# Two-layer trunk: gMLP, RWKV, cross-attention and feed-forward blocks

A Trainium2 kernel in Tile, and a series of changes to it. Each change is traced through the code, then its result is given.

The kernel runs a 1024-by-1024 activation through two layers, with weights split into high and low parts so that `mm3` forms each product from three TensorE matmuls into PSUM banks. ScalarE and VectorE evacuate the banks into rotating SBUF tiles, and scratch tensors in DRAM carry data between phases. Side work is written as generators on two queues; `tick` steps the head of each queue, so the order of ticks fixes the order in which the code issues reads and writes. The RWKV layer handles four batches (two halves of the sequence, four head pairs each) through `rwkv_prep`, `rwkv_solve`, `rwkv_merge`, `rwkv_chunks` and `rwkv_post`. Dependencies follow that code order, and a pool's `bufs`, unless a tile names its own, bounds how many tiles of one tag live at once.

## The inputs

The reference program's inputs, by name, type and shape:

~~~text
x: float32 [1, 1024, 1024]
mem: float32 [1, 256, 1024]
norm_gains: float32 [2, 6, 1024]
mem_norm_gains: float32 [2, 1024]
xa_wq: float32 [2, 1024, 1024]
xa_wkv: float32 [2, 1024, 2048]
xa_wo: float32 [2, 1024, 1024]
ffn_w_in: float32 [2, 1024, 5632]
ffn_w_out: float32 [2, 2816, 1024]
gm_w_in: float32 [1, 1024, 2048]
gm_b_in: float32 [1, 2048]
gm_ln_g: float32 [1, 1024]
gm_ln_b: float32 [1, 1024]
gm_w_s: float32 [1, 8, 128, 128]
gm_b_s: float32 [1, 8, 128]
gm_w_out: float32 [1, 1024, 1024]
rw_mix: float32 [1, 6, 1024]
rw_w_rkv: float32 [1, 3, 1024, 1024]
rw_w0: float32 [1, 1024]
rw_w1: float32 [1, 1024, 64]
rw_w2: float32 [1, 64, 1024]
rw_a0: float32 [1, 1024]
rw_a1: float32 [1, 1024, 64]
rw_a2: float32 [1, 64, 1024]
rw_g1: float32 [1, 1024, 160]
rw_g2: float32 [1, 160, 1024]
rw_k_k: float32 [1, 1024]
rw_k_a: float32 [1, 1024]
rw_r_k: float32 [1, 16, 64]
rw_ln_g: float32 [1, 1024]
rw_ln_b: float32 [1, 1024]
rw_w_o: float32 [1, 1024, 1024]
rw_v0: float32 [0, 1024]
rw_v1: float32 [0, 1024, 32]
rw_v2: float32 [0, 32, 1024]
~~~

## The kernel

This version passes the check below. Parts that the changes do not touch are left out, as marked.

~~~python
from contextlib import ExitStack
import concourse.bass as bass
import concourse.tile as tile
from concourse import mybir
from concourse.masks import make_identity
F32 = mybir.dt.float32
F32R = mybir.dt.float32r
BF16 = mybir.dt.bfloat16
AF = mybir.ActivationFunctionType
ALU = mybir.AluOpType
AX = mybir.AxisListType
PSUM = bass.MemoryType.PSUM
P = 128
S = 1024
D = 1024
KD = D // P
NT = S // P
D_FF = 2816
RMS_EPS = 1e-6
LN_EPS = 1e-5
class Trunk:
    def __init__(self, tc, ctx, I):
        self.tc, self.nc, self.I = tc, tc.nc, I
        nc = self.nc
        ep = ctx.enter_context
        self.const = ep(tc.tile_pool(name="const", bufs=1))
        self.sm = ep(tc.tile_pool(name="sm", bufs=20))
        self.ps = ep(tc.tile_pool(name="ps", bufs=8, space=PSUM))
        self.A = ep(tc.tile_pool(name="A", bufs=32))
        self.ident = self.const.tile([P, P], F32, name="ident")
        make_identity(nc, self.ident)
        self.junk = self.const.tile([P, 512], BF16, name="junk")
        self.ndram = 0
        self.fp32_in = False
        self.tasks = [[], []]
        self.open_main(3, 5, 4)
    def open_main(self, wr, wp, t4, side="right"):
        self.main = ExitStack()
        ep = self.main.enter_context
        self.wr = ep(self.tc.tile_pool(name="wr", bufs=wr, reuse_waits="tile", side=side))
        self.wp = ep(self.tc.tile_pool(name="wp", bufs=wp, reuse_waits="tile", side=side))
        self.t4 = ep(self.tc.tile_pool(name="t4", bufs=t4, reuse_waits="tile", side=side))
        self.gb = ep(self.tc.tile_pool(name="gb", bufs=2, reuse_waits="tile", side=side))
    def close_main(self):
        self.main.close()
    def later(self, task, q=0):
        self.tasks[q].append(task)
    def tick(self, n=1):
        for _ in range(n):
            for q in self.tasks:
                if q:
                    try:
                        next(q[0])
                    except StopIteration:
                        q.pop(0)
    def drain(self, q=None):
        while any(self.tasks) if q is None else self.tasks[q]:
            self.tick()
    def x(self, half):
        while half not in self.xT:
            assert any(self.tasks)
            self.tick()
        return self.xT[half]
    def order(self, n, lead):
        return [(m, 0) for m in range(lead)] + [(m, 1) for m in range(lead)] + [(m, h) for m in range(lead, n) for h in range(2)]
    def a32(self):
        return self.A.tile([P, D], F32, name="a", tag="a")
    def a32r(self):
        return self.A.tile([P, D], F32R, name="a", tag="a")
    def bank(self):
        return self.ps.tile([P, 512], F32, name="ps", tag="ps")
    def small(self, n=1):
        return self.sm.tile([P, n], F32, name="sm", tag="sm")
    def tmp(self):
        return self.t4.tile([P, D], F32, name="t4", tag="t4")
    def dram(self, shape, dtype=F32):
        self.ndram += 1
        return self.tc.dram_tile(shape, dtype, name=f"scr{self.ndram}")
    def split(self, hi, lo, src):
        self.nc.scalar.copy(hi, src)
        self.nc.vector.tensor_sub(lo, src, hi)
    def wsplit(self, dma_pairs):
        nc = self.nc
        raw = self.wr.tile([P, D], F32, name="wr", tag="wr")
        for dst, src in dma_pairs(raw):
            nc.sync.dma_start(dst, src)
        hi = self.wp.tile([P, D], F32R, name="wh", tag="wh")
        lo = self.wp.tile([P, D], F32R, name="wl", tag="wl")
        self.split(hi, lo, raw)
        return hi, lo
    def wcols(self, w, c0):
        def f(raw):
            return [(raw.rearrange("p (k c) -> p k c", k=KD),
                     w[:, c0:c0 + P].rearrange("(k p) c -> p k c", p=P))]
        hi, lo = self.wsplit(f)
        return hi.rearrange("p (k c) -> p k c", k=KD), lo.rearrange("p (k c) -> p k c", k=KD)
    def wrows(self, w, r0, c0=0):
        return self.wsplit(lambda raw: [(raw, w[r0:r0 + P, c0:c0 + D])])
    def mm3(self, out, ah, al, bh, bl, start, stop):
        nc = self.nc
        nc.tensor.matmul(out, lhsT=ah, rhs=bh, start=start, stop=False)
        nc.tensor.matmul(out, lhsT=ah, rhs=bl, start=False, stop=False)
        nc.tensor.matmul(out, lhsT=al, rhs=bh, start=False, stop=stop)
    def wrows2(self, w, r0, c0):
        def f(raw):
            return [(raw.rearrange("p (k c) -> p k c", k=2),
                     w[r0:r0 + 2 * P, c0:c0 + 512].rearrange("(k p) c -> p k c", p=P))]
        hi, lo = self.wsplit(f)
        return hi.rearrange("p (k c) -> p k c", k=2), lo.rearrange("p (k c) -> p k c", k=2)
    def proj_cols(self, w, xT, n=512, rate=1):
        ps = self.bank()
        wh, wl = w
        xh, xl = xT
        for k in range(KD):
            self.mm3(ps[:, :n], wh[:, k, :], wl[:, k, :], xh[k], xl[k], k == 0, k == KD - 1)
            if k % 4 == 3:
                self.tick(rate)
        return ps
    def rows_pass(self, xT, half, w, c0, evac, rate=1):
        xh, xl = xT
        for c in range(2):
            banks = [self.bank() for _ in range(4)]
            for kk in range(KD // 2):
                wh, wl = self.wrows2(w, kk * 2 * P, c0 + c * 512)
                for k2 in range(2):
                    k = 2 * kk + k2
                    for t in range(4):
                        ts_ = slice(t * P, (t + 1) * P)
                        self.mm3(banks[t], xh[k][:, ts_], xl[k][:, ts_], wh[:, k2, :], wl[:, k2, :], k == 0, k == KD - 1)
                    self.tick(rate)
            for t in range(4):
                evac(c, half * 4 + t, banks[t])
    def chunks(self):
        out = []
        for _ in range(2):
            tl = [self.a32r() for _ in range(KD // 2)]
            out.append([tl[k // 2][:, (k % 2) * 512:(k % 2) * 512 + 512] for k in range(KD)])
        return out
# ... lines 139 to 154 left out
    def gain_bc(self, row, g=None):
        if g is None:
            g = self.gb.tile([P, D], F32, name="gb", tag="gb")
        self.nc.sync.dma_start(g, row.partition_broadcast(P))
        return g
    def sumsq(self, ss, src):
        for c in range(2):
            self.nc.scalar.activation(self.junk, src[:, c * 512:c * 512 + 512], AF.Square, accum_out=ss[:, c:c + 1])
    def sums(self, n):
        s = self.small(2 * n)
        return s, s.rearrange("p (c n) -> p c n", c=2)
    def rstd2(self, s, n, scale, eps):
        self.nc.vector.tensor_add(s[:, 0:n], s[:, 0:n], s[:, n:2 * n])
        return self.rstd(s[:, 0:n], scale, eps)
# ... lines 169 to 206 left out
    def closer(self, gpost_row, xin, xout, gpre_row):
# ... lines 208 to 211 left out
        fp32_in = self.fp32_in
        def close(tiles, hs, s):
            n = len(tiles)
            xr = []
            for t in tiles:
                xr.append(self.tmp())
                nc.sync.dma_start(xr[-1], xin[t * P:(t + 1) * P, :])
            yield
            r = self.rstd2(s, n, 1.0 / D, RMS_EPS)
            yield
            s, s3 = self.sums(n)
            for i, t in enumerate(tiles):
                nc.vector.scalar_tensor_tensor(out=xr[i], in0=hs[i], scalar=r[:, i:i + 1], in1=xr[i], op0=ALU.mult, op1=ALU.add)
                nc.sync.dma_start(xout[t * P:(t + 1) * P, :], xr[i])
                if gpre is not None:
                    self.sumsq(s3[:, :, i], xr[i])
                yield
            if gpre is None:
                return
            r = self.rstd2(s, n, 1.0 / D, RMS_EPS)
            yield
            for i in range(n):
                nc.vector.scalar_tensor_tensor(out=hs[i], in0=xr[i], scalar=r[:, i:i + 1], in1=gpre, op0=ALU.mult, op1=ALU.mult)
            yield
            self.fp32_in = fp32_in
            yield from self.turn(tiles[0] // 4, hs)
        close.gpost, close.follow = gpost, gpre is not None
        return close
    def out_half(self, x, half, w, close, rate=1):
        nc = self.nc
        hs = []
        s, s3 = self.sums(4)
        def evac(c, t, ps):
            i = t % 4
            if c == 0:
                hs.append(self.a32())
            cs = slice(c * 512, c * 512 + 512)
            nc.scalar.activation(self.junk, ps, AF.Square, accum_out=s3[:, c:c + 1, i])
            nc.vector.tensor_mul(hs[i][:, cs], ps, close.gpost[:, cs])
        self.rows_pass(x, half, w, 0, evac, rate)
        return close(range(half * 4, half * 4 + 4), hs, s)
    def out_rows(self, xT, w, close, rate=1):
        task = self.out_half(xT(0), 0, w, close, rate)
        x = xT(1)
        self.later(task)
        self.later(self.out_half(x, 1, w, close, rate))
# ... lines 258 to 306 left out
    def params(self, parts):
# ... lines 308 to 316 left out
        out = self.const.tile([P, n], F32, name="pcol")
        nc.vector.tensor_copy(out, ps[:, :n])
        return out
    def gmlp(self, w_in, b_in, ln_b, w_s, b_s, w_out, bu, lng, between, mk_close):
        nc = self.nc
        E = {}
# ... lines 323 to 350 left out
        bv = self.gain_bc(b_in[D:])
        def gate(half, vs):
            if half == 0:
                E["mixed"] = [self.a32() for _ in range(KD)]
            mixed = E["mixed"]
            wth, wtl, q = E["w"]
            s = self.small(4)
            for i in range(4):
                nc.scalar.activation(vs[i], vs[i], AF.Gelu, accum_out=s[:, i:i + 1])
                yield
            nm = self.small(4)
            nc.vector.tensor_scalar_mul(nm, s, -1.0 / D)
            ss, ss3 = self.sums(4)
            for i in range(4):
                for c in range(2):
                    nc.scalar.activation(self.junk, vs[i][:, c * 512:c * 512 + 512], AF.Square, bias=nm[:, i:i + 1],
                                         accum_out=ss3[:, c:c + 1, i])
            yield
            r = self.rstd2(ss, 4, 1.0 / D, LN_EPS)
            yield
            for i in range(4):
                nc.vector.tensor_scalar(vs[i], vs[i], nm[:, i:i + 1], r[:, i:i + 1], op0=ALU.add, op1=ALU.mult)
                vh, vl = self.a32r(), self.a32r()
                self.split(vh, vl, vs[i])
                yield
                ts_ = slice((half * 4 + i) * P, (half * 4 + i + 1) * P)
                for j in range(2):
                    pm = self.bank()
                    for g4 in range(4):
                        gs = slice((4 * j + g4) * P, (4 * j + g4 + 1) * P)
                        self.mm3(pm[:, g4 * P:(g4 + 1) * P], vh[:, gs], vl[:, gs], wth[:, gs], wtl[:, gs], True, True)
                    for g4 in range(4):
                        g = 4 * j + g4
                        nc.vector.scalar_tensor_tensor(out=mixed[g][:, ts_], in0=pm[:, g4 * P:(g4 + 1) * P], scalar=lng[:, g:g + 1],
                                                       in1=q[:, g * P:(g + 1) * P], op0=ALU.mult, op1=ALU.add)
                    yield
            E[half] = True
        for half in range(2):
            vs = []
            def evac(c, t, ps):
                cs = slice(c * 512, c * 512 + 512)
                if c == 0:
                    vs.append(self.tmp())
                nc.vector.tensor_add(vs[t % 4][:, cs], ps, bv[:, cs])
# ... lines 395 to 448 left out
    def mem_kv(self, mem, wkv):
# ... lines 450 to 453 left out
        for h in range(4):
            kt = self.A.tile([P, 2, 512], F32R, name="a", tag="a")
# ... lines 456 to 469 left out
        for mt in range(2):
            vt = [self.A.tile([P, 4, 256], F32R, name="a", tag="a") for _ in range(2)]
# ... lines 472 to 562 left out
        def xT(half):
            if half == 1:
                self.drain()
            return oc[half]
        self.out_rows(xT, wo, mk_close(), 2)
    def rwkv_consts(self, pool):
        nc = self.nc
        self.mask = pool.tile([P, 2, 1, 64], F32, name="mask")
# ... lines 571 to 576 left out
        self.chunk_on = pool.tile([P, 512], BF16, name="chunk_on")
# ... lines 578 to 593 left out
    def shifted(self, out, half, i, C):
        xh, xl = [], []
        for kk in range(KD // 2):
            for x, y in zip((xh, xl), self.mixed(half, i, kk, C)):
                x += [y[:, :512], y[:, 512:]]
            yield
        out[half] = xh, xl
    def lora_in(self, w, c0, n, reps):
        m = reps * n
        def f(raw):
            v = raw[:, 0:KD * m].rearrange("p (k c) -> p k c", k=KD)
            return [(v[:, :, r * n:r * n + n], w[:, c0:c0 + n].rearrange("(k p) c -> p k c", p=P)) for r in range(reps)]
        nc = self.nc
        raw = self.wr.tile([P, D], F32, name="wr", tag="wr")
        for dst, src in f(raw):
            nc.sync.dma_start(dst, src)
        hi = self.wp.tile([P, D], F32R, name="wh", tag="wh")
        lo = self.wp.tile([P, D], F32R, name="wl", tag="wl")
        self.split(hi[:, :KD * m], lo[:, :KD * m], raw[:, :KD * m])
        return [x[:, :KD * m].rearrange("p (k c) -> p k c", k=KD) for x in (hi, lo)]
    def lora_stack(self, w, r0, n):
        nc = self.nc
        raw = self.wr.tile([P, D], F32, name="wr", tag="wr")
        for r in range(2):
            nc.sync.dma_start(raw[r * n:r * n + n, :], w[r0:r0 + n, :])
        st = self.a32r()
        nc.scalar.copy(st[0:2 * n, :], raw[0:2 * n, :])
        nc.vector.tensor_sub(st[n:2 * n, :], raw[n:2 * n, :], st[n:2 * n, :])
        return st
    def lora_mid(self, half, i, C, parts):
# ... lines 624 to 636 left out
        for ps, (w, n, reps, func, hi, lo) in zip(banks, parts):
            m = reps * n
            t = self.tmp()
            if func is None:
                nc.scalar.copy(t[0:m, 0:512], ps[0:m, :])
            else:
                nc.scalar.activation(t[0:m, 0:512], ps[0:m, :], func)
            nc.scalar.copy(hi[0:m, sl], t[0:m, 0:512])
            nc.vector.tensor_sub(lo[0:n, sl], t[0:n, 0:512], hi[0:n, sl])
            yield
    def rwkv_keys(self, W, C, d, half, x):
        nc = self.nc
        sl = slice(half * 512, half * 512 + 512)
        ssb = self.bank()
        for m in range(KD):
            w = self.wcols(W["rkv"][1], m * P)
            kt = self.tmp()
            ps = self.proj_cols(w, x)
            nc.scalar.copy(kt[:, :512], ps)
            nc.scalar.activation(kt[:, 512:], ps, AF.Square, scale=C["k_k"][:, m:m + 1])
            for t in range(4):
                nc.tensor.matmul(ssb[:, t * 16 + 2 * m:t * 16 + 2 * m + 2], lhsT=kt[:, 512 + t * P:512 + (t + 1) * P], rhs=self.sel, start=True, stop=True)
            nc.sync.dma_start(d["k"][m, :, sl], kt[:, :512])
        self.later(self.rwkv_norms(ssb, d["rn"][:, sl]))
    def rwkv_norms(self, ssb, rn):
        nc = self.nc
# ... lines 663 to 670 left out
        yield
        ps = self.bank()
        for t in range(4):
            nc.tensor.transpose(ps[0:16, t * P:(t + 1) * P], v[:, t * 16:(t + 1) * 16], self.ident)
        t = self.tmp()
        nc.scalar.copy(t[0:16, :512], ps[0:16, :])
        nc.sync.dma_start(rn, t[0:16, :512])
        yield
    def rwkv_cols(self, w, d, half, x, rate=1):
        nc = self.nc
        for m in range(KD):
            rt = self.tmp()[:, :512]
            ps = self.proj_cols(self.wcols(w, m * P), x, rate=rate)
            nc.scalar.copy(rt, ps)
            nc.sync.dma_start(d[m, :, half * 512:half * 512 + 512], rt)
    def rwkv_rows(self, w, d, half, x):
        nc = self.nc
        vs = []
        def evac(c, t, ps):
            if c == 0:
                vs.append(self.tmp())
            v = vs[t % 4]
            nc.scalar.copy(v[:, c * 512:c * 512 + 512], ps)
            if c == 1:
                nc.sync.dma_start(d[t * P:(t + 1) * P, :], v)
        self.rows_pass(x, half, w, 0, evac)
    def rwkv_project(self, W, C, filler, before_last, D_):
        nc = self.nc
        d = {n: self.dram([KD, P, S]) for n in ("k", "r", "sig", "kkn", "km", "b", "g", "z")}
        d["v"] = self.dram([S, D])
        d["rn"] = self.dram([16, S])
        D_.append(d)
        self.sel = self.const.tile([P, 2], F32, name="sel")
        nc.gpsimd.memset(self.sel, 0.0)
        nc.gpsimd.memset(self.sel[0:64, 0:1], 1.0)
        nc.gpsimd.memset(self.sel[64:128, 1:2], 1.0)
        def lora(i, w1, w2, func, out):
            w = self.lora_in(W[w1], 0, 64, 2)
            th, tl = self.a32r(), self.a32r()
            for half in range(2):
                yield from self.lora_mid(half, i, C, [(w, 64, 2, func, th, tl)])
            st = self.lora_stack(W[w2], 0, 64)
            for m in range(KD):
                ms = slice(m * P, (m + 1) * P)
                for half in range(2):
                    sl = slice(half * 512, half * 512 + 512)
                    ps = self.bank()
                    nc.tensor.matmul(ps, lhsT=st[:, ms], rhs=th[:, sl], start=True, stop=False)
                    nc.tensor.matmul(ps, lhsT=st[0:64, ms], rhs=tl[0:64, sl], start=False, stop=True)
                    out(m, sl, ps)
                yield
        def decay(m, sl, ps):
            o = self.tmp()[:, :512]
            nc.scalar.activation(o, ps, AF.Sigmoid, bias=C["w0"][:, m:m + 1])
            nc.sync.dma_start(d["sig"][m, :, sl], o)
        def rate(m, sl, ps):
            kk, ab = [self.a32().rearrange("p (i t) -> p i t", i=2) for _ in range(2)]
            k, kkn, b, km = kk[:, 0], kk[:, 1], ab[:, 0], ab[:, 1]
            nc.sync.dma_start(k, d["k"][m, :, sl])
            for h in range(2):
# ... lines 731 to 739 left out
        G = {}
        def gate():
            wA = self.lora_in(W["g1"], 0, P, 1)
            wB = self.lora_in(W["g1"], P, 32, 2)
            gt = G["t"] = [self.a32r() for _ in range(4)]
            for half in range(2):
                yield from self.lora_mid(half, 5, C, [(wA, P, 1, AF.Sigmoid, gt[0], gt[1]), (wB, 32, 2, AF.Sigmoid, gt[2], gt[3])])
        xs = [{}, {}, {}]
        units = [(j, half) for j in range(3) for half in range(2)]
        mixes = (1, 2, 0)
        others = {0: lora(3, "w1", "w2", AF.Tanh, decay), 2: lora(4, "a1", "a2", None, rate), 3: gate()}
        def first():
            while 0 not in self.xT:
                yield
            yield from self.shifted(xs[0], 0, 1, C)
        self.later(first(), 1)
        filler()
        for u, (j, half) in enumerate(units):
            if u + 1 < len(units):
                j2, h2 = units[u + 1]
                self.later(self.shifted(xs[j2], h2, mixes[j2], C))
            if u in others:
                self.later(others[u], 1)
            while half not in xs[j]:
                self.tick()
            x = xs[j].pop(half)
            if u == 5:
                self.drain()
                self.hF = None
                before_last()
            if j == 0:
                self.rwkv_keys(W, C, d, half, x)
            elif j == 1:
                self.rwkv_rows(W["rkv"][2], d["v"], half, x)
            else:
                self.rwkv_cols(W["rkv"][0], d["r"], half, x, 3 if u == 5 else 1)
        def gate_out():
            gh, gl, gh2, gl2 = G["t"]
            g2h, g2l = self.wrows(W["g2"], 0)
            st = self.lora_stack(W["g2"], P, 32)
            for m in range(KD):
                ms = slice(m * P, (m + 1) * P)
                o = self.tmp()
                for half in range(2):
                    sl = slice(half * 512, half * 512 + 512)
                    ps = self.bank()
                    self.mm3(ps, g2h[:, ms], g2l[:, ms], gh[:, sl], gl[:, sl], True, False)
                    nc.tensor.matmul(ps, lhsT=st[0:64, ms], rhs=gh2[0:64, sl], start=False, stop=False)
                    nc.tensor.matmul(ps, lhsT=st[0:32, ms], rhs=gl2[0:32, sl], start=False, stop=True)
                    nc.scalar.copy(o[:, sl], ps)
                nc.sync.dma_start(d["g"][m], o)
                self.tick(2)
        return d, gate_out
    def rwkv_prep(self, R, B, pi, p, half, d, C):
        nc = self.nc
        T = B["T"][pi] = {}
        sl = slice(half * 512, half * 512 + 512)
        ck = lambda x: x.rearrange("p (c t) -> p c t", t=64)
        tt = lambda: R["tt"].tile([P, 512], F32, name="tt", tag="tt")
        ld = {}
        for n in ("sig", "kkn", "b", "km", "r"):
            ld[n] = R["ld"].tile([P, 512], F32, name="ld", tag="ld")
# ... lines 802 to 805 left out
        mid = self.small(8)
        nc.vector.tensor_copy(mid, ck(L)[:, :, 31])
        nc.vector.tensor_tensor(out=ck(L), in0=ck(L), in1=mid.rearrange("p (c o) -> p c o", o=1).broadcast_to([P, 8, 64]), op=ALU.subtract)
        kdec = 0.6065306597126334
        e0, em = self.small(8), self.small(8)
# ... lines 811 to 816 left out
        T["D"] = R["D"].tile([P, 9], F32, name="D", tag="D")
        nc.vector.tensor_mul(T["D"][:, 0:7], ck(ee)[:, 0:7, 63], em[:, 1:8])
        nc.vector.tensor_copy(T["D"][:, 7:8], ck(ee)[:, 7, 63:64])
        nc.vector.tensor_copy(T["D"][:, 8:9], em[:, 0:1])
        AR = T["AR"] = self.A.tile([P, 8, 2, 64], F32, name="ar", tag="a")
        trans = lambda shape: R["bk"].tile(shape, F32, name="bk", tag="bk") if "bk" in R else self.A.tile(shape, F32, name="bk", tag="a")
        BK = trans([P, 8, 2, 64])
# ... lines 824 to 833 left out
        T["bo"] = R["D"].tile([P, 8], F32, name="bo", tag="bo")
        nc.scalar.copy(T["bo"], pb[:, 0:8])
        GA = trans([P, 2, 8, 64])
        T["GR"] = self.A.tile([P, 2, 8, 64], F32, name="gr", tag="a")
        T["BT"] = self.A.tile([P, 8, P], F32, name="bt", tag="a")
# ... lines 839 to 855 left out
        for bl in range(2):
            s = slice(bl * 32, bl * 32 + 32)
            nc.sync.dma_start(B["D1"][bl, pi].rearrange("h c i t -> i (h c) t"), ga[s, :, s])
        nc.sync.dma_start(B["D4"][pi].rearrange("i h c t -> i (h c) t"), ga[0:32, :, 32:64])
        UV = T["UV"] = self.A.tile([P, 8, 2, 64], F32, name="uv", tag="a")
        nc.sync.dma_start(UV[64:128].rearrange("i c h v -> i c (h v)"),
                          d["v"][half * 512:half * 512 + 512, p * P:(p + 1) * P].rearrange("(c i) n -> i c n", i=64))
        for q in range(2):
            ps = self.bank()
            for c in range(4):
                for h in range(2):
                    o = c * P + h * 64
                    nc.tensor.matmul(ps[0:64, o:o + 64], lhsT=GA[64:128, h, q * 4 + c, :], rhs=UV[64:128, q * 4 + c, h, :], start=True, stop=True)
            nc.scalar.copy(UV[0:64, q * 4:q * 4 + 4].rearrange("i c h v -> i c (h v)"), ps[0:64].rearrange("i (c n) -> i c n", c=4))
            yield
    def rwkv_batch(self):
        return {"T": [None] * 4,
                "D1": self.dram([2, 4, 2, 8, 32, 32]),
                "D2": self.dram([2, 4, 2, 8, 32, 32]),
                "D3": self.dram([4, 32, 2, 8, 32]), "D4": self.dram([4, 32, 2, 8, 32])}
    def rwkv_solve(self, R, B):
        nc = self.nc
        fl = lambda x: x.rearrange("b p h c i t -> (b p h c) (i t)")
        A = R["inv"].tile([P, 32, 32], F32, name="invA", tag="invA")
        nc.sync.dma_start(A.rearrange("p i t -> p (i t)"), fl(B["D1"]))
        Z = R["inv"].tile([P, 32, 32], F32, name="invZ", tag="invZ")
        nc.gpsimd.memset(Z, 0.0)
        nc.gpsimd.memset(Z.rearrange("p i t -> p (i t)")[:, 0:1024:33], 1.0)
        yield
        pend = None
        for i in range(31):
            for t in range(i + 1, min(i + 3, 32)):
                nc.vector.scalar_tensor_tensor(out=Z[:, 0:i + 1, t], in0=Z[:, 0:i + 1, i], scalar=A[:, i, t:t + 1], in1=Z[:, 0:i + 1, t],
                                               op0=ALU.mult, op1=ALU.add)
            if pend:
                nc.vector.tensor_add(pend[0], pend[0], pend[1])
                pend = None
            n = 29 - i
            if n > 0:
                pr = R["inv"].tile([P, 256], F32, name="invP", tag="invP", bufs=3)[:, 0:(i + 1) * n].rearrange("p (j t) -> p j t", j=i + 1)
                nc.gpsimd.tensor_mul(pr, Z[:, 0:i + 1, i:i + 1].broadcast_to([P, i + 1, n]),
                                     A[:, i:i + 1, i + 3:32].broadcast_to([P, i + 1, n]))
                pend = Z[:, 0:i + 1, i + 3:32], pr
            yield
        X = R["inv"].tile([64, 32, 32], F32, name="invX", tag="invA")
        nc.gpsimd.tensor_copy(X, Z[0:64].rearrange("p j t -> p t j"))
        nc.sync.dma_start(fl(B["D2"]), Z.rearrange("p i t -> p (i t)"))
        for p in range(4):
            nc.sync.dma_start(B["D3"][p].rearrange("i h c t -> (h c) i t"), X[p * 16:p * 16 + 16])
        yield
    def rwkv_merge(self, R, B):
        nc = self.nc
        Ts = B["T"]
        x1 = R["inv"].tile([P, 2, 2, 8, 32], F32, name="x1", tag="invA")
        for i, n in enumerate(("D3", "D4")):
            nc.sync.dma_start(x1[:, i].rearrange("i h c t -> i (h c t)"), B[n].rearrange("p i h c t -> (p i) (h c t)"))
        for pi, T in enumerate(Ts):
            T["Z"] = R["Z"][pi // 2][64 * (pi % 2):64 * (pi % 2) + 64]
            for bl in range(2):
                s = slice(bl * 32, bl * 32 + 32)
                nc.sync.dma_start(T["Z"].rearrange("p h c t -> p (h c) t")[s, :, s], B["D2"][bl, pi].rearrange("h c i t -> i (h c) t"))
        yield
        tt = R["inv"].tile([P, 2, 512], F32, name="x1t", tag="invZ")
        tt = [tt[:, i] for i in range(2)]
        for pi, T in enumerate(Ts):
            r0 = 64 * (pi % 2)
            hi = slice(r0 + 32, r0 + 64)
            p1 = self.bank()
            ps = slice(pi * 32, pi * 32 + 32)
            for h in range(2):
                for c in range(8):
                    o = (h * 8 + c) * 32
                    nc.tensor.matmul(p1[hi, o:o + 32], lhsT=x1[ps, 1, h, c, :], rhs=x1[ps, 0, h, c, :], start=True, stop=True,
                                     tile_position=(pi * 32, r0 + 32))
            nc.scalar.copy(tt[pi // 2][hi, :], p1[hi, :])
            yield
        for pi, T in enumerate(Ts):
            r0 = 64 * (pi % 2)
            lo, hi = slice(r0, r0 + 32), slice(r0 + 32, r0 + 64)
            zt = R["Z"][pi // 2]
            p2 = self.bank()
            for h in range(2):
                for c in range(8):
                    o = (h * 8 + c) * 32
                    nc.tensor.matmul(p2[lo, o:o + 32], lhsT=tt[pi // 2][hi, o:o + 32], rhs=zt[hi, h, c, 32:64], start=True, stop=True,
                                     tile_position=(r0 + 32, r0))
            nc.scalar.copy(zt[lo, :, :, 32:64], p2[lo, :].rearrange("p (h c t) -> p h c t", h=2, c=8))
            yield
    def rwkv_chunks(self, R, B, ps_, half, states):
        nc = self.nc
        Ts = B["T"]
        for pi, p in enumerate(ps_):
            if half == 0:
                states[p] = [R["st"].tile([P, P], F32, name="s", tag=f"s{p}", bufs=2) for _ in range(2)]
                for x in states[p]:
                    nc.gpsimd.memset(x, 0.0)
            else:
                s0, s1 = states[p]
                nc.scalar.activation(s1, s0, AF.Copy, scale=Ts[pi]["D"][:, 8:9])
                states[p] = [s1, s0]
        for c in range(8):
            for pi, p in enumerate(ps_):
                T = Ts[pi]
                AR, UV, Z, BT, GR = T["AR"], T["UV"], T["Z"], T["BT"], T["GR"]
                zr = slice(64 * (pi % 2), 64 * (pi % 2) + 64)
                bk = self.bank()
                rhs, u, sp = bk[zr, 0:128], bk[0:64, 128:256], bk[:, 256:320]
                s0, s1 = states[p]
                first, last = half == 0 and c == 0, half == 1 and c == 7
                rs = R["st"].tile([P, P], F32, name="rs", tag="rs", bufs=4)
                uvc = UV[0:64, c].rearrange("i h v -> i (h v)")
                if first:
                    nc.scalar.copy(rs[zr, :], uvc)
                else:
                    nc.tensor.matmul(rhs, lhsT=AR[:, c, 0, :], rhs=s0, start=True, stop=True)
                    nc.vector.tensor_add(rs[zr, :], rhs, uvc)
                for h in range(2):
                    ho = slice(h * 64, h * 64 + 64)
                    nc.tensor.matmul(u[:, ho], lhsT=Z[:, h, c, :], rhs=rs[zr, ho], start=True, stop=True)
                nc.scalar.copy(uvc, u)
                if not last:
                    for h in range(2):
                        hs = slice(h * 64, h * 64 + 64)
                        nc.tensor.matmul(sp[hs, :], lhsT=BT[:, c, hs], rhs=UV[:, c, h, :], start=True, stop=True)
                to = slice((c % 2) * 64, (c % 2) * 64 + 64)
                yo = bk[to, 320:448]
                if not first:
                    nc.tensor.matmul(yo, lhsT=AR[:, c, 1, :], rhs=s0, start=True, stop=False)
                for h in range(2):
                    nc.tensor.matmul(yo[:, h * 64:h * 64 + 64], lhsT=GR[:, h, c, :], rhs=UV[:, c, h, :], start=first, stop=first or h == 1)
                if not last:
                    dc = T["D"][:, c:c + 1]
                    if first:
                        for h in range(2):
                            hs = slice(h * 64, h * 64 + 64)
                            nc.vector.tensor_scalar_mul(s1[hs, hs], sp[hs, :], dc[hs, :])
                    else:
                        ds = R["st"].tile([P, P], F32, name="ds", tag="ds", bufs=3)
                        nc.scalar.activation(ds, s0, AF.Copy, scale=dc)
                        for h in range(2):
                            hs = slice(h * 64, h * 64 + 64)
                            nc.vector.scalar_tensor_tensor(out=s1[hs, hs], in0=sp[hs, :], scalar=dc[hs, :], in1=ds[hs, hs], op0=ALU.mult, op1=ALU.add)
                nc.scalar.copy(AR[to, c - c % 2].rearrange("i a v -> i (a v)"), yo)
                states[p] = [s1, s0]
                yield
    def rwkv_post(self, R, B, pi, p, half, d, C):
        nc = self.nc
        T = B["T"][pi]
        sl = slice(half * 512, half * 512 + 512)
        last = half == 1 and p >= 4
        ld = lambda n: self.a32()[:, :512] if last else R["po"].tile([P, 512], F32, name=n, tag="po")
        eng = nc.vector if last else nc.gpsimd
        vt, yc = ld("vt"), ld("yc")
        nc.sync.dma_start(vt.rearrange("p (t c) -> p t c", t=4), d["v"][sl, p * P:(p + 1) * P].rearrange("(t p) c -> p t c", p=P))
        yv = T["AR"].rearrange("p (j q) a t -> p j q (a t)", q=2)[:, :, 0, :].rearrange("p j (h v) -> p j h v", h=2)
        mu = self.small(8)
        nc.vector.tensor_reduce(mu.rearrange("p (j h) -> p j h", h=2), yv, axis=AX.X, op=ALU.add)
        nc.vector.tensor_scalar_mul(mu, mu, 1.0 / 64)
        y4 = lambda x: x.rearrange("p (j h v) -> p j h v", j=4, h=2)
        bc = lambda x: x.rearrange("p (j h o) -> p j h o", h=2, o=1).broadcast_to([P, 4, 2, 64])
        eng.tensor_tensor(out=y4(yc), in0=yv, in1=bc(mu), op=ALU.subtract)
        nc.gpsimd.tensor_mul(y4(vt), y4(vt), bc(T["bo"]))
        B["T"][pi] = None
        sq = self.bank()
        nc.scalar.activation(sq, yc, AF.Square)
        yield
        yield
        ss = self.small(8)
        nc.vector.tensor_reduce(ss, sq.rearrange("p (c v) -> p c v", c=8), axis=AX.X, op=ALU.add)
        r = self.rstd(ss, 1.0 / 64, 64e-5)
        nc.gpsimd.tensor_mul(y4(yc), y4(yc), bc(r))
        g = ld("g")
        nc.sync.dma_start(g, d["g"][p, :, sl])
        yield
        yield
        ps = self.bank()
        for t in range(4):
            nc.tensor.transpose(ps[:, t * P:(t + 1) * P], yc[:, t * P:(t + 1) * P], self.ident)
        z = yc
        nc.scalar.activation(z, ps, AF.Identity, scale=C["ln_g"][:, p:p + 1], bias=C["ln_b"][:, p:p + 1])
        pv = self.bank()
        for t in range(4):
            nc.tensor.transpose(pv[:, t * P:(t + 1) * P], vt[:, t * P:(t + 1) * P], self.ident)
        nc.vector.tensor_add(z, z, pv)
        eng.tensor_mul(z, z, g)
        nc.sync.dma_start(d["z"][p, :, sl], z)
        yield
    def rwkv(self, W, C, filler, mk_close):
        nc = self.nc
        batches = [(ps_, half) for half in range(2) for ps_ in ((0, 1, 2, 3), (4, 5, 6, 7))]
        B = [self.rwkv_batch() for _ in batches]
        R, states = {}, {}
        left, top, right = ExitStack(), ExitStack(), ExitStack()
        def pools(stack, side, *nb):
            for n, bufs in nb:
                R[n] = stack.enter_context(self.tc.tile_pool(name="r" + n, bufs=bufs, reuse_waits="tile", side=side))
        def stagger(gens, lag):
            gens = list(gens)
            done = [False] * len(gens)
            n = 0
            while not all(done):
                for i, g in enumerate(gens):
                    if n >= i * lag and not done[i]:
                        try:
                            next(g)
                        except StopIteration:
                            done[i] = True
                n += 1
                yield
        def prep(b):
            return stagger([self.rwkv_prep(R, B[b], pi, p, batches[b][1], D_[0], C) for pi, p in enumerate(batches[b][0])], 6)
        def chunks(b):
            yield from self.rwkv_chunks(R, B[b], *batches[b], states)
        def post(b):
            return stagger([self.rwkv_post(R, B[b], pi, p, batches[b][1], D_[0], C) for pi, p in enumerate(batches[b][0])], 1 if b == 3 else 5)
        def run(*gens, rate=1):
            for g in gens:
                for _ in g:
                    self.tick(rate)
        def gated(half):
            xh, xl = self.chunks()
            for k in range(KD):
                t = R["ld"].tile([P, 512], F32, name="zt", tag="ld")
                nc.sync.dma_start(t, D_[0]["z"][k, :, half * 512:half * 512 + 512])
                self.split(xh[k], xl[k], t)
            return xh, xl
        D_ = []
        def before_last():
            self.close_main()
            pools(left, "left", ("inv", 1), ("D", 8))
            self.rwkv_consts(left.enter_context(self.tc.tile_pool(name="rconst", bufs=1, reuse_waits="tile", side="left")))
            pools(left, "left", ("ld", 7))
            pools(top, "left", ("tt", 4))
            self.open_main(2, 3, 2)
            self.later(prep(0))
        d, gate_out = self.rwkv_project(W, C, filler, before_last, D_)
        self.drain()
        self.later(self.rwkv_solve(R, B[0]))
        gate_out()
        self.close_main()
        pools(top, "left", ("bk", 4))
        pools(right, "right", ("z", 1), ("st", 1), ("po", 3))
        R["Z"] = [R["z"].tile([P, 2, 8, 64], F32, name=f"z{i}", tag=f"z{i}") for i in range(2)]
        for z in R["Z"]:
            nc.gpsimd.memset(z[32:64, :, :, 0:32], 0.0)
            nc.gpsimd.memset(z[96:128, :, :, 0:32], 0.0)
        self.drain()
        self.later(prep(1))
        run(self.rwkv_merge(R, B[0]))
        run(chunks(0))
        self.drain()
        run(self.rwkv_solve(R, B[1]))
        self.later(post(0), 1)
        run(prep(2))
        self.drain()
        run(self.rwkv_merge(R, B[1]), self.rwkv_solve(R, B[2]), chunks(1))
        run(self.rwkv_merge(R, B[2]))
        self.later(post(1), 1)
        self.later(prep(3))
        run(chunks(2))
        self.drain()
        top.close()
        self.open_main(2, 2, 1, "left")
        run(self.rwkv_solve(R, B[3]))
        self.later(post(2), 1)
        gain, tmp = self.gain_bc, self.tmp
        self.gain_bc = lambda row: gain(row, self.a32())
        self.tmp = self.a32
        close = mk_close()
        x = gated(0)
        first = self.out_half(x, 0, W["o"], close, 2)
        self.drain()
        self.later(first, 1)
        run(self.rwkv_merge(R, B[3]), chunks(3))
        self.drain()
        run(post(3))
        x = gated(1)
        self.gain_bc, self.tmp = gain, tmp
        self.close_main()
        right.close()
        left.close()
        self.open_main(3, 5, 4)
        self.later(self.out_half(x, 1, W["o"], close))
    def rwkv_params(self, cols):
        nc = self.nc
        C = {"mix": cols[:, 0:48]}
        for i, n in enumerate(("w0", "a0", "k_k", "k_a", "r_k", "ln_g", "ln_b")):
            C[n] = cols[:, 48 + 8 * i:56 + 8 * i]
        C["omm"] = self.const.tile([P, 48], F32, name="omm")
        nc.vector.tensor_scalar(C["omm"], C["mix"], -1.0, 1.0, op0=ALU.mult, op1=ALU.add)
        C["omka"] = self.const.tile([P, KD], F32, name="omka")
        nc.vector.tensor_scalar(C["omka"], C["k_a"], -1.0, 1.0, op0=ALU.mult, op1=ALU.add)
        return C
def trunk(tc, ctx, I, out):
    T = Trunk(tc, ctx, I)
    ng = I["norm_gains"]
    rows = lambda a: a.rearrange("(m p) -> m p", p=P)
    cols = T.params([rows(I["gm_b_in"][0][:D]), rows(I["gm_ln_g"][0]), I["rw_mix"][0].rearrange("i (m p) -> (i m) p", p=P)]
                    + [rows(I["rw_" + n][0]) for n in ("w0", "a0", "k_k", "k_a")]
                    + [rows(I["rw_r_k"][0].rearrange("h n -> (h n)"))]
                    + [rows(I["rw_" + n][0]) for n in ("ln_g", "ln_b")])
    C = T.rwkv_params(cols[:, 16:])
    W = {"rkv": I["rw_w_rkv"][0], "o": I["rw_w_o"][0]}
    for n in ("w1", "w2", "a1", "a2", "g1", "g2"):
        W[n] = I["rw_" + n][0]
    xs = [I["x"][0]] + [T.dram([S, D]) for _ in range(5)] + [out[0]]
    gains = [ng[i, j] for i in range(2) for j in range(6)] + [None]
    def mk(n):
        def f():
            T.fp32_in = n == 2
            if n == 2:
                mem_in(1)
            return T.closer(gains[2 * n + 1], xs[n], xs[n + 1], gains[2 * n + 2])
        return f
# ... lines 1170 to 1172 left out
    def mem_in(i):
        mem[i] = []
        T.later(T.mem_in(I["mem"][0], I["mem_norm_gains"][i], mem[i]), i)
    def mem_kv(i):
        while not mem[i]:
            T.tick()
        kvs.append(T.mem_kv(mem[i], I["xa_wkv"][i]))
    for i in range(2):
        if i == 0:
            mem_in(0)
            T.gmlp(I["gm_w_in"][0], I["gm_b_in"][0], I["gm_ln_b"][0], I["gm_w_s"][0], I["gm_b_s"][0], I["gm_w_out"][0],
                   cols[:, 0:8], cols[:, 8:16], lambda: mem_kv(0), mk(0))
        else:
            T.rwkv(W, C, lambda: mem_kv(1), mk(3))
        T.xattn(kvs[i], I["xa_wq"][i], I["xa_wo"][i], mk(3 * i + 1))
        T.ffn(I["ffn_w_in"][i], I["ffn_w_out"][i], mk(3 * i + 2))
    T.drain()
    T.close_main()
_INS = ["x", "mem", "norm_gains", "mem_norm_gains", "xa_wq", "xa_wkv", "xa_wo", "ffn_w_in", "ffn_w_out",
# ... lines 1192 to 1194 left out
def kernel(**inputs):
    import numpy as np
    import concourse.bacc as bacc
    from concourse.bass_utils import run_bass_kernel_spmd
    nc = bacc.Bacc("TRN2", target_bir_lowering=False, num_devices=1)
    arrays, I = {}, {}
    for name in _INS:
        a = np.ascontiguousarray(inputs[name])
        arrays[f"in_{name}"] = a
        I[name] = nc.dram_tensor(f"in_{name}", a.shape, mybir.dt.from_np(a.dtype), kind="ExternalInput").ap()
    out = nc.dram_tensor("out", (1, S, D), F32, kind="ExternalOutput").ap()
# ... lines 1206 to 1210 left out
~~~

## The check

Each version is built for the chip and then run in the instruction-level simulator with its race detector on. The run must end, and the outputs must be finite and agree with the reference within bounds. A version can fail by a data race (a PSUM bank conflict among them), a semaphore race, a deadlock, NaN or inf, wrong values, a read of memory that it has not written, or a refusal by the build. The simulator fills memory that was never written with NaN and refuses most reads of bytes that still belong to an earlier tile. Tile gives a tile its slot at its first write; tiles of one tag take their slots in the order in which the code first writes them, while other ready work may be reordered; a deadlock over slots is found when the kernel is built.

## Change 1, to the kernel above

This one passes the check and is taken as given; a later change starts from it.

~~~diff
--- before.py
+++ after.py
@@ -687,12 +687,12 @@
         nc = self.nc
         vs = []
         def evac(c, t, ps):
-            if c == 0:
+            if t % 2 == 0:
                 vs.append(self.tmp())
-            v = vs[t % 4]
-            nc.scalar.copy(v[:, c * 512:c * 512 + 512], ps)
-            if c == 1:
-                nc.sync.dma_start(d[t * P:(t + 1) * P, :], v)
+            v = vs[-1].rearrange("p (t c) -> p t c", t=2)
+            nc.scalar.copy(v[:, t % 2], ps)
+            if t % 2 == 1:
+                nc.sync.dma_start(d[(t - 1) * P:(t + 1) * P, c * 512:c * 512 + 512].rearrange("(t p) c -> p t c", p=P), v)
         self.rows_pass(x, half, w, 0, evac)
     def rwkv_project(self, W, C, filler, before_last, D_):
         nc = self.nc
@@ -747,7 +747,7 @@
         xs = [{}, {}, {}]
         units = [(j, half) for j in range(3) for half in range(2)]
         mixes = (1, 2, 0)
-        others = {0: lora(3, "w1", "w2", AF.Tanh, decay), 2: lora(4, "a1", "a2", None, rate), 3: gate()}
+        others = [lora(3, "w1", "w2", AF.Tanh, decay), lora(4, "a1", "a2", None, rate), gate()]
         def first():
             while 0 not in self.xT:
                 yield
@@ -758,8 +758,8 @@
             if u + 1 < len(units):
                 j2, h2 = units[u + 1]
                 self.later(self.shifted(xs[j2], h2, mixes[j2], C))
-            if u in others:
-                self.later(others[u], 1)
+            if u == 0:
+                self.tasks[1] += others
             while half not in xs[j]:
                 self.tick()
             x = xs[j].pop(half)
~~~

## Change 2, on top of change 1

~~~diff
--- before.py
+++ after.py
@@ -25,7 +25,9 @@
         ep = ctx.enter_context
         self.const = ep(tc.tile_pool(name="const", bufs=1))
         self.sm = ep(tc.tile_pool(name="sm", bufs=20))
-        self.ps = ep(tc.tile_pool(name="ps", bufs=8, space=PSUM))
+        self.psum = ExitStack()
+        ctx.callback(lambda: self.psum.close())
+        self.open_psum(8)
         self.A = ep(tc.tile_pool(name="A", bufs=32))
         self.ident = self.const.tile([P, P], F32, name="ident")
         make_identity(nc, self.ident)
@@ -41,6 +43,11 @@
         self.wp = ep(self.tc.tile_pool(name="wp", bufs=wp, reuse_waits="tile", side=side))
         self.t4 = ep(self.tc.tile_pool(name="t4", bufs=t4, reuse_waits="tile", side=side))
         self.gb = ep(self.tc.tile_pool(name="gb", bufs=2, reuse_waits="tile", side=side))
+    def open_psum(self, ps, ck=0):
+        self.psum.close()
+        self.psum = ExitStack()
+        self.ps = self.psum.enter_context(self.tc.tile_pool(name="ps", bufs=ps, space=PSUM, reuse_waits="tile"))
+        self.ck = self.psum.enter_context(self.tc.tile_pool(name="ck", bufs=ck, space=PSUM, reuse_waits="tile")) if ck else None
     def close_main(self):
         self.main.close()
     def later(self, task, q=0):
@@ -69,6 +76,8 @@
         return self.A.tile([P, D], F32R, name="a", tag="a")
     def bank(self):
         return self.ps.tile([P, 512], F32, name="ps", tag="ps")
+    def bank_ck(self):
+        return self.ck.tile([P, 512], F32, name="ck", tag="ck")
     def small(self, n=1):
         return self.sm.tile([P, n], F32, name="sm", tag="sm")
     def tmp(self):
@@ -718,7 +727,10 @@
                     nc.tensor.matmul(ps, lhsT=st[:, ms], rhs=th[:, sl], start=True, stop=False)
                     nc.tensor.matmul(ps, lhsT=st[0:64, ms], rhs=tl[0:64, sl], start=False, stop=True)
                     out(m, sl, ps)
-                yield
+                    if out is rate:
+                        yield
+                if out is not rate:
+                    yield
         def decay(m, sl, ps):
             o = self.tmp()[:, :512]
             nc.scalar.activation(o, ps, AF.Sigmoid, bias=C["w0"][:, m:m + 1])
@@ -917,10 +929,13 @@
         yield
         tt = R["inv"].tile([P, 2, 512], F32, name="x1t", tag="invZ")
         tt = [tt[:, i] for i in range(2)]
+        pb = []
         for pi, T in enumerate(Ts):
             r0 = 64 * (pi % 2)
             hi = slice(r0 + 32, r0 + 64)
-            p1 = self.bank()
+            if pi % 2 == 0:
+                pb.append(self.bank_ck())
+            p1 = pb[pi // 2]
             ps = slice(pi * 32, pi * 32 + 32)
             for h in range(2):
                 for c in range(8):
@@ -933,7 +948,7 @@
             r0 = 64 * (pi % 2)
             lo, hi = slice(r0, r0 + 32), slice(r0 + 32, r0 + 64)
             zt = R["Z"][pi // 2]
-            p2 = self.bank()
+            p2 = pb[pi // 2]
             for h in range(2):
                 for c in range(8):
                     o = (h * 8 + c) * 32
@@ -958,7 +973,7 @@
                 T = Ts[pi]
                 AR, UV, Z, BT, GR = T["AR"], T["UV"], T["Z"], T["BT"], T["GR"]
                 zr = slice(64 * (pi % 2), 64 * (pi % 2) + 64)
-                bk = self.bank()
+                bk = self.bank_ck()
                 rhs, u, sp = bk[zr, 0:128], bk[0:64, 128:256], bk[:, 256:320]
                 s0, s1 = states[p]
                 first, last = half == 0 and c == 0, half == 1 and c == 7
@@ -1087,6 +1102,7 @@
             pools(left, "left", ("ld", 7))
             pools(top, "left", ("tt", 4))
             self.open_main(2, 3, 2)
+            self.open_psum(4, 4)
             self.later(prep(0))
         d, gate_out = self.rwkv_project(W, C, filler, before_last, D_)
         self.drain()
@@ -1104,19 +1120,27 @@
         run(self.rwkv_merge(R, B[0]))
         run(chunks(0))
         self.drain()
-        run(self.rwkv_solve(R, B[1]))
+        run(self.rwkv_solve(R, B[1]), self.rwkv_merge(R, B[1]))
         self.later(post(0), 1)
-        run(prep(2))
+        p2 = prep(2)
+        for _ in range(15):
+            next(p2)
+            self.tick()
+        self.later(p2)
+        run(chunks(1))
         self.drain()
-        run(self.rwkv_merge(R, B[1]), self.rwkv_solve(R, B[2]), chunks(1))
-        run(self.rwkv_merge(R, B[2]))
+        run(self.rwkv_solve(R, B[2]), self.rwkv_merge(R, B[2]))
         self.later(post(1), 1)
-        self.later(prep(3))
+        p3 = prep(3)
+        for _ in range(15):
+            next(p3)
+            self.tick()
+        self.later(p3)
         run(chunks(2))
         self.drain()
         top.close()
         self.open_main(2, 2, 1, "left")
-        run(self.rwkv_solve(R, B[3]))
+        run(self.rwkv_solve(R, B[3]), self.rwkv_merge(R, B[3]))
         self.later(post(2), 1)
         gain, tmp = self.gain_bc, self.tmp
         self.gain_bc = lambda row: gain(row, self.a32())
@@ -1126,7 +1150,7 @@
         first = self.out_half(x, 0, W["o"], close, 2)
         self.drain()
         self.later(first, 1)
-        run(self.rwkv_merge(R, B[3]), chunks(3))
+        run(chunks(3))
         self.drain()
         run(post(3))
         x = gated(1)
@@ -1135,6 +1159,7 @@
         right.close()
         left.close()
         self.open_main(3, 5, 4)
+        self.open_psum(8)
         self.later(self.out_half(x, 1, W["o"], close))
     def rwkv_params(self, cols):
         nc = self.nc
~~~

The change splits PSUM into `ps` and `ck` pools of four banks for the scan, shares banks between `p1` and `p2`, and queues the rest of `prep(2)` and `prep(3)` beside `chunks(1)` and `chunks(2)`. Two things are to be checked: whether `p1` and `p2` use disjoint parts of each shared bank, and whether `A` slots free up for every tile of the queued preps.

`p1` writes rows 32–63 or 96–127 of its shared bank and `p2` writes rows 0–31 or 64–95. These are four separate quadrants, and the Trainium skill's PSUM page says a starting matmul clears only the quadrants it writes. For `A`, the printed lines of `rwkv_prep` take `AR`, `GR`, `BT` and `UV` per pair; `chunks` and the first step of each post end the older batch's use of them. Neither place decides.

`ps` now has four banks, and `rows_pass`, called by `out_half(x, 0, W["o"], close, 2)`, takes all four. Its ticks step `post(2)`: after `k` = 0 comes `sq = self.bank()`, a fifth bank; after `k` = 1 comes `ss = self.small(8)`, first written by reducing `sq`. Only after `k` = 7 does `evac` first write `s`, through `accum_out=s3[:, c:c + 1, i]`.

`ss` and `s` share tag `sm`, so `s` must follow `ss`. `sq` waits for a bank, every bank waits for its square into `s`, `s` waits for `ss`, and `ss` waits for `sq`. Meanwhile `vt`, `yc` and `g` fill the three `po` slots, stopping the next pair's `vt`.

Verdict: it deadlocks.

Result: the version deadlocked.

~~~text
DeadlockException: Deadlock detected!
Tile vt_18172 (needed by I-18174, InstDMACopy from kernel.py::1024) is waiting for a slot of tag 'po' of pool 'rpo' (bufs=3); all of that tag's slots are held by g_18138, vt_18101, yc_18102.
Tile ps_18109 (needed by I-18110, InstActivation from kernel.py::1035) is waiting for a slot of tag 'ps' (without tag= or offset=, a tile's tag is its name) of pool 'ps' (bufs=4); all of that tag's slots are held by ps_18079, ps_18080, ps_18081, ps_18082.
Tile wh_18445 (needed by I-18447, InstTensorCopy from kernel.py::89) is waiting for a slot of tag 'wh' (without tag= or offset=, a tile's tag is its name) of pool 'wp' (bufs=2); all of that tag's slots are held by wh_18354, wh_18415.
[cut]
~~~

## Change 3, to the kernel above

~~~diff
--- before.py
+++ after.py
@@ -1065,6 +1065,7 @@
         def prep(b):
             return stagger([self.rwkv_prep(R, B[b], pi, p, batches[b][1], D_[0], C) for pi, p in enumerate(batches[b][0])], 6)
         def chunks(b):
+            yield from self.rwkv_merge(R, B[b])
             yield from self.rwkv_chunks(R, B[b], *batches[b], states)
         def post(b):
             return stagger([self.rwkv_post(R, B[b], pi, p, batches[b][1], D_[0], C) for pi, p in enumerate(batches[b][0])], 1 if b == 3 else 5)
@@ -1108,15 +1109,16 @@
         self.later(post(0), 1)
         run(prep(2))
         self.drain()
-        run(self.rwkv_merge(R, B[1]), self.rwkv_solve(R, B[2]), chunks(1))
-        run(self.rwkv_merge(R, B[2]))
+        self.later(self.rwkv_solve(R, B[2]))
+        run(chunks(1))
+        self.drain()
         self.later(post(1), 1)
         self.later(prep(3))
         run(chunks(2))
         self.drain()
         top.close()
         self.open_main(2, 2, 1, "left")
-        run(self.rwkv_solve(R, B[3]))
+        self.later(self.rwkv_solve(R, B[3]))
         self.later(post(2), 1)
         gain, tmp = self.gain_bc, self.tmp
         self.gain_bc = lambda row: gain(row, self.a32())
@@ -1126,7 +1128,7 @@
         first = self.out_half(x, 0, W["o"], close, 2)
         self.drain()
         self.later(first, 1)
-        run(self.rwkv_merge(R, B[3]), chunks(3))
+        run(chunks(3))
         self.drain()
         run(post(3))
         x = gated(1)
~~~

The change makes `chunks` begin with `rwkv_merge`, keeps the separate merge of `B[0]`, and queues the solves of `B[2]` and `B[3]` as tasks. Two things are to be checked: whether the `invA` and `invZ` tiles of `rwkv_merge` on `B[1]` and `rwkv_solve` on `B[2]` can take turns without a circular wait, and whether merging `B[0]` twice leaves `R["Z"]` the same.

Pool `inv` has one slot each for `invA` and `invZ`. `chunks(1)` first loads `x1` of `B[1]` into `invA`; the tick after it makes the solve of `B[2]` load `A` and memset `Z`; the next merge step writes `x1t`. The order is therefore `x1`, `A`, `X` on `invA` and `Z`, `x1t` on `invZ`. `x1` is read only by the `p1` matmuls, which need four of eight banks and never `x1t`, so it is released. `A` then loads, and the solve runs without banks. `X` follows `A`, the `D2` store ends `Z`, and `x1t` gets its slot. No wait leads back. The solve's 33 steps fit in 9 + 32 ticks, and `self.drain()` precedes the merge in `chunks(2)`; another precedes `chunks(3)`.

The merge of `B[0]` reads `D2`, `D3` and `D4`, which no later step of that batch writes. It reloads both diagonal blocks of `T["Z"]`, reads `zt[hi, h, c, 32:64]` and writes `zt[lo, :, :, 32:64]` from matmuls with `start=True`. The written block is not an input of the merge, so the second merge stores the same values.

Verdict: it passes the check.

Result: the version passed the check.

## Change 4, on top of change 3

~~~diff
--- before.py
+++ after.py
@@ -1100,12 +1100,14 @@
         for z in R["Z"]:
             nc.gpsimd.memset(z[32:64, :, :, 0:32], 0.0)
             nc.gpsimd.memset(z[96:128, :, :, 0:32], 0.0)
-        self.drain()
-        self.later(prep(1))
-        run(self.rwkv_merge(R, B[0]))
+        p1 = prep(1)
+        while any(self.tasks):
+            next(p1)
+            self.tick(2)
+        self.later(p1)
         run(chunks(0))
         self.drain()
-        run(self.rwkv_solve(R, B[1]))
+        self.later(self.rwkv_solve(R, B[1]))
         self.later(post(0), 1)
         run(prep(2))
         self.drain()
~~~

The change steps `prep(1)` while the queued tasks finish, drops the separate merge of `B[0]`, and queues the solve of `B[1]` beside `prep(2)`. Two things are to be checked: whether `p1` still has steps left at each `next(p1)` until the queues are empty, and whether `rwkv_solve` has written `D2` and `D3` of `B[1]` before the merge in `chunks(1)` reads them.

`rwkv_solve` yields once after its loads, 31 times in its loop and once after its stores, so it takes 34 calls including the one that ends it. `gate_out` makes 8 × 2 = 16 of them through `self.tick(2)`. The queues were drained before that, so 18 calls remain and the `while` loop runs 9 times, with 9 calls of `next(p1)`. `prep(1)` is a `stagger` of four generators with lag 6: the fourth starts only at `n` = 18, and each round yields, so at least 19 steps exist. `next(p1)` never runs out. The 33rd call, which stores `D2` and `D3` of `B[0]`, falls inside the loop, before the merge in `chunks(0)` loads them.

For `B[1]`, `self.drain()` after `run(chunks(0))` finishes `prep(1)`, so `D1` is stored before the solve is queued. The ticks of `run(prep(2))` advance the solve, and the `self.drain()` behind it runs whatever is left. Its stores to `D2` and `D3` are therefore issued before `chunks(1)` starts its merge, and the loads depend on them.

Verdict: it passes the check.

Result: the version passed the check.

## Change 5, to the kernel above

~~~diff
--- before.py
+++ after.py
@@ -1099,7 +1099,6 @@
         for z in R["Z"]:
             nc.gpsimd.memset(z[32:64, :, :, 0:32], 0.0)
             nc.gpsimd.memset(z[96:128, :, :, 0:32], 0.0)
-        self.drain()
         self.later(prep(1))
         run(self.rwkv_merge(R, B[0]))
         run(chunks(0))
~~~

The change removes the `self.drain()` that stood between the memsets of `R["Z"]` and the queueing of `prep(1)`. Two things are to be checked: whether `rwkv_solve` on `B[0]` has issued its stores to `D2` and `D3` before `rwkv_merge` loads them, and whether `x1` and `x1t` can get the `invA` and `invZ` slots that the solve's tiles use.

`rwkv_solve` on `B[0]` is queued just before `gate_out()`, which ticks 8 × 2 = 16 times. The first step loads `A`, and the other 15 run `i` = 0 to 14. The stores to `D2` and `D3` stand in step 33, so 17 steps are outstanding. `close_main`, the pool lines and the memsets tick nothing. `run` executes `rwkv_merge` up to its first `yield` before its first tick, so the loads of `B["D3"]` and `B["D2"][bl, pi]` precede the stores in code. Dependencies follow code order: the stores wait for the loads, not the reverse.

On `invA`, `x1` waits until the solve has finished with `A`, and `X` follows once the `p1` matmuls, in four of eight banks, have read `x1`. `Z` then ends and `x1t` takes `invZ`, so the slots close no circle and the build goes through.

The `D2` load goes into `R["Z"]`, which already has its slots, so it need not wait for `invA` and meets the fault before the `D3` load does. It reads a tensor nobody has written, all of it NaN.

Verdict: it produces NaN or inf.

Result: the version produced NaN or inf.

~~~text
NonfiniteError: scr8_9465 has 16384 nan elements, 100%
~~~
